# A change to a kernel

A Trainium2 kernel in Tile. Each change is traced through the code before it is run; then its result is given, and at the end why.

## The inputs

From the reference program:

~~~python
D_MODEL = 2048
BATCH = 1
SEQ = 256
DEPTH = 4
N_MIXERS = 3
EPS = 1e-6
BLOCK = 128
NEG_INF = -1e30
N_BUCKETS = 32
MAX_DISTANCE = 128
N_BIAS_HEADS = 32
MEM_LEN = 256
MEM_HEADS = 4
MEM_HEAD_DIM = 256
MEM_WIDTH = MEM_HEADS * MEM_HEAD_DIM
SELF_WIDTH = D_MODEL
BRANCH_WIDTH = SELF_WIDTH + MEM_WIDTH
A_HEADS = 16
A_Q_LORA = 1536
A_KV_LORA = 512
A_NOPE = 128
A_ROPE = 64
A_V = 128
ROPE_THETA = 10000.0
A_IN = A_Q_LORA + A_KV_LORA + A_ROPE + MEM_WIDTH + BRANCH_WIDTH
B_HEADS = N_BIAS_HEADS
B_KV_HEADS = 4
B_HEAD_DIM = 64
IDX_HEADS = 16
IDX_DIM = 64
IDX_TOPK_MAX = 256
B_IN = (B_HEADS * B_HEAD_DIM + 2 * B_KV_HEADS * B_HEAD_DIM + IDX_HEADS * IDX_DIM
        + IDX_DIM + IDX_HEADS + MEM_WIDTH + BRANCH_WIDTH)
C_HEADS = N_BIAS_HEADS
C_KV_HEADS = 4
C_HEAD_DIM = 64
WINDOW = 128
C_IN = C_HEADS * C_HEAD_DIM + 2 * C_KV_HEADS * C_HEAD_DIM + MEM_WIDTH + BRANCH_WIDTH
N_A = (DEPTH + 2) // 3
N_B = (DEPTH + 1) // 3
N_C = DEPTH // 3
_drawn_inputs = setup_inputs
def setup_inputs(seed: int = 0) -> dict:
    key = jax.random.key(seed)
    ks = jax.random.split(key, 16)
    nrm = jax.random.normal
    f32 = jnp.float32
    return {
        "x": nrm(ks[0], (BATCH, SEQ, D_MODEL), f32),
        "mem": nrm(ks[1], (BATCH, MEM_LEN, D_MODEL), f32),
        "norm_in": 1.0 + 0.02 * nrm(ks[2], (DEPTH, D_MODEL), f32),
        "final_norm": 1.0 + 0.02 * nrm(ks[3], (D_MODEL,), f32),
        "mem_norm": 1.0 + 0.02 * nrm(ks[4], (D_MODEL,), f32),
        "rel_bias": 0.2 * nrm(ks[5], (N_BUCKETS, N_BIAS_HEADS), f32),
        "w_in_a": nrm(ks[6], (N_A, D_MODEL, A_IN), f32) * D_MODEL ** -0.5,
        "a_q_norm": 1.0 + 0.02 * nrm(ks[7], (N_A, A_Q_LORA), f32),
        "w_uq": nrm(ks[8], (N_A, A_Q_LORA, A_HEADS * (A_NOPE + A_ROPE)), f32) * A_Q_LORA ** -0.5,
        "a_kv_norm": 1.0 + 0.02 * nrm(ks[9], (N_A, A_KV_LORA), f32),
        "w_ukv": nrm(ks[10], (N_A, A_KV_LORA, A_HEADS * (A_NOPE + A_V)), f32) * A_KV_LORA ** -0.5,
        "w_in_b": nrm(ks[11], (N_B, D_MODEL, B_IN), f32) * D_MODEL ** -0.5,
        "w_in_c": nrm(ks[12], (N_C, D_MODEL, C_IN), f32) * D_MODEL ** -0.5,
        "c_sinks": nrm(ks[13], (N_C, C_HEADS), f32),
        "w_mem_kv": nrm(ks[14], (DEPTH, D_MODEL, 2 * MEM_WIDTH), f32) * D_MODEL ** -0.5,
        "w_out": nrm(ks[15], (DEPTH, BRANCH_WIDTH, D_MODEL), f32) * BRANCH_WIDTH ** -0.5,
    }
def setup_inputs(seed=0):
    import zlib
    import numpy as np
    out = dict(_drawn_inputs(seed))
    spreads = {}
    factors = {'norm_in': 3.601,
     'final_norm': 2.943,
     'mem_norm': 8.0,
     'a_q_norm': 8.0,
     'a_kv_norm': 8.0,
     'c_sinks': 5.247}
    for name, (base, spread) in spreads.items():
        noise = np.random.default_rng([zlib.crc32(name.encode()), seed]).standard_normal(out[name].shape)
        drawn = base * np.exp(spread * noise) if base else spread * noise
        out[name] = __import__('jax').numpy.asarray(drawn.astype(out[name].dtype))
    for name, factor in factors.items():
        out[name] = (out[name] * factor).astype(out[name].dtype)
    return out
~~~

## The kernel

This version passes the check below. Parts that the changes do not touch are left out, as marked.

~~~python
import math
from contextlib import ExitStack
import concourse.bass as bass
import concourse.tile as tile
from concourse import mybir
from concourse._compat import with_exitstack
F32 = mybir.dt.float32
F32R = mybir.dt.float32r
I32 = mybir.dt.int32
AF = mybir.ActivationFunctionType
OP = mybir.AluOpType
AX = mybir.AxisListType
P = 128
# ... lines 14 to 24 left out
BACK, USE, WBACK, WAIT = 4, 11, 3, 10
# ... lines 26 to 36 left out
def kernel_body(ctx: ExitStack, tc: tile.TileContext, a: dict, out: bass.AP,
# ... lines 38 to 48 left out
    def tmp(name, n=512, dt=F32):
        return wk.tile([P, n], dt, name=name, tag=f"t{n}", bufs=4)
# ... lines 51 to 55 left out
    def copy_act(o, i, scale=1.0):
        inst = nc.scalar.activation(o, i, AF.Copy, scale=scale)
        if pinned:
            tc.keep_in_program_order(inst)
# ... lines 60 to 63 left out
    def late(inst):
        behind = newest.get(inst.ins.engine)
        if behind is not None:
            tc.add_manual_dep(inst.ins, behind.name,
                              mybir.DependencyInfo(mybir.DependencyClass.NoSync, mybir.DependencyReason.DATA),
                              reason="behind the newest weights")
    def split(hi, lo, src):
        copy_act(hi, src)
        nc.vector.tensor_sub(lo, src, f32(hi))
    def late_copy(o, i, scale=1.0):
        late(nc.scalar.activation(o, i, AF.Copy, scale=scale))
    def late_split(hi, lo, src):
        late_copy(hi, src)
        late(nc.vector.tensor_sub(lo, src, f32(hi)))
    xc = cst.tile([P, 4, 2, 512], F32, name="xc")
    def x_part(t, c0, n):
        return xc[:, c0 // 512, t, c0 % 512:c0 % 512 + n]
# ... lines 81 to 93 left out
    mft = [Features(a["l_mem"], c, **(dict(tag="gT", bufs=2) if c == 3 else {})) for c in range(4)]
# ... lines 95 to 105 left out
    for _ in range(WARM):
# ... lines 107 to 115 left out
    def late_constants():
# ... lines 117 to 124 left out
        nc.vector.tensor_scalar(nsink, nsink, -1.0, None, op0=OP.mult)
# ... lines 126 to 144 left out
    def not_before(col):
        tc.keep_in_program_order(nc.gpsimd.tensor_copy(small("tick", 1), col))
    def rsqrt_mean(dst, ssq, n):
        m = ssq.shape[-1]
        v = small("rv", m)
        nc.vector.tensor_scalar(v, ssq, 1.0 / n, EPS, op0=OP.mult, op1=OP.add)
        i0 = small("ri", m, I32)
        nc.vector.tensor_scalar(i0, v.bitcast(I32), 1, None, op0=OP.arith_shift_right)
        i1 = small("rj", m, I32)
        nc.vector.tensor_scalar(i1, i0, -1.0, float(0x5F3759DF), op0=OP.mult, op1=OP.add)
        y = i1.bitcast(F32)
        for it in range(3):
            u = small("ru", m)
            nc.vector.scalar_tensor_tensor(u, y, -0.5, y, op0=OP.mult, op1=OP.mult)
# ... lines 159 to 161 left out
            nc.vector.scalar_tensor_tensor(y2, w, 1.5, y, op0=OP.add, op1=OP.mult)
            y = y2
    def spread(dst, cols):
        pr = misc("spr")
        dg = tmp("dg")[:, :S]
        for t in range(2):
            nc.vector.tensor_scalar(dg[:, t * P:(t + 1) * P], ident, cols[:, t:t + 1], None, op0=OP.mult)
        dr_ = tmp("dgr", dt=F32R).rearrange("p (v c) -> p v c", v=2)
# ... lines 170 to 173 left out
    def to_features(dst, t, src, gcol, n=4):
# ... lines 175 to 177 left out
        xg = tmp("xg")
# ... lines 179 to 184 left out
    def weighted_parts(dst, src, k, gcol):
        g = gvec[:, gcol + k:gcol + k + 1]
        copy_act(dst[:, 0, k, :], src[:, k, :], scale=g)
        nc.vector.scalar_tensor_tensor(dst[:, 1, k, :], src[:, k, :], g, f32(dst)[:, 0, k, :],
                                       op0=OP.mult, op1=OP.subtract)
    def square_sum(col, src):
        junk = tmp("junk")
        return nc.scalar.activation(junk[:, :src.shape[-1]], src, AF.Square, accum_out=col)
    def stage(w, k0, m, cols, each=None):
# ... lines 194 to 205 left out
        else:
            c0, r, step, off, width = cols
            for k in range(m):
                nc.sync.dma_start(dst[:, k, :].rearrange("p (r c) -> p r c", r=r),
                                  src[:, k, c0:c0 + r * step].rearrange("p (r c) -> p r c", r=r)
                                  [:, :, off:off + width])
        return wr, n
    steps = []
# ... lines 214 to 225 stand in the diff
                continue
            room[0] -= cost
            jobs.remove(job)
            run()
    def in_turn(pieces, then=None, cost=1):
        pieces = list(pieces)
        def one():
            pieces.pop(0)()
            if pieces:
                after(0, one, cost)
# ... lines 236 to 243 stand in the diff
                steps.pop(0)
    def other_work():
        tick()
        advance()
    def turn_blocks(et, m0, src, step=1):
        n = src.shape[-1] // P
        nc.vector.transpose(et[:, :, m0:m0 + step * (n - 1) + 1:step, :],
                            src.rearrange("p (m j c) -> p j m c", j=4, c=32))
    def turned(src, et=None):
        et = tmp("et") if et is None else et
        turn_blocks(et.rearrange("p (j m c) -> p j m c", j=4, c=32), 0, src)
        return et
    def put(ets, d=None):
        u, n = len(ets), ets[0].shape[-1] // 4
        if d is None:
            d = dr.tile([u, 4, 32, 4, n], F32, name="turned", tag=f"turned{u * n}", bufs=6)
        for t, et in enumerate(ets):
            weight_op(nc.gpsimd.dma_start(d[t].rearrange("i p j n -> (i p) (j n)"), et))
        return d
    def get(dst, d):
        n = d.shape[-1]
        for j in range(4):
            inst = nc.gpsimd.dma_start(dst[32 * j:32 * j + 32].rearrange("p (i n) -> p i n", n=n),
                                       d[:, :, :, j, :].rearrange("t i p n -> p (t i) n"))
# ... lines 268 to 278 stand in the diff
    def pq_tile():
        return act.tile([P, 8, 4, 32], F32, name="fq", tag="pq", bufs=PQ)
    def from_rows(acc):
        return put([turned(acc[:, t, :]) for t in range(2)])
    def gained(dst, gcol, n=4):
        def use(t):
            def two(m0):
                for m in range(m0, m0 + 2):
                    g = gvec[:, gcol + m:gcol + m + 1]
                    src = t[:, :, m, :]
                    hi, lo = (dst[:, v, m, :].rearrange("p (u c) -> p u c", c=32) for v in range(2))
                    late_copy(hi, src, scale=g)
                    late(nc.vector.scalar_tensor_tensor(lo, src, g, f32(hi), op0=OP.mult, op1=OP.subtract))
            return [lambda m=m: two(m) for m in range(0, n, 2)],
        return use
# ... lines 294 to 300 left out
    def exact_parts(hi, lo):
        late_split(hi, lo, f32(lo))
    def parts_of(wr, c0, n):
        wh = wp.tile([P, 512], F32R, name="wh", tag="wh", bufs=WS)
        wl = wp.tile([P, 512], F32R, name="wl", tag="wl", bufs=WS)
        inst = nc.scalar.activation(wh[:, :n], wr[:, c0:c0 + n], AF.Copy)
# ... lines 307 to 309 left out
        weight_op(nc.vector.tensor_sub(wl[:, :n], wr[:, c0:c0 + n], f32(wh)[:, :n]))
        return wh, wl
    def rows_by(xt, kts, w, k0, cols, name, prepare=None, each=None, exact_first=False):
        pair = ps.tile([P, 2, 512], F32, name=f"acc_{name}", tag="acc", bufs=2)
        acc = [pair[:, t, :] for t in range(2)]
        for s in range(0, kts, ST):
# ... lines 316 to 318 left out
            for k in range(m):
                if prepare:
                    prepare(s + k)
                wh, wl = parts_of(wr, k * n, n)
                q = xt[(s + k) // 4]
                seq = [(t, v, w_) for t in range(2) for v, w_ in ((0, wh), (0, wl), (1, wh))]
                if exact_first:
                    seq.sort(key=lambda z: z[2] is wl)
                for n_, (t, v, w_) in enumerate(seq):
                    later = [z for z in seq[n_ + 1:] if z[0] == t]
                    inst = nc.tensor.matmul(acc[t][:, :n], q[:, v, (s + k) % 4, t * P:(t + 1) * P], w_[:, :n],
# ... lines 330 to 336 stand in the diff
        acc = [pair[:, 0, :], pair[:, 1, :]] + [misc(f"acc_{name}") for _ in tiles[2:]]
        n = tiles[-1][0] + tiles[-1][1]
        per, each = ST * 512 // n, 512 // n
        for s in range(0, kts, per):
            m = min(per, kts - s)
            wr, _ = stage(w, s, m, (c0, n))
            other_work()
            for k2 in range(0, m, each):
# ... lines 345 to 355 left out
    class Norm:
# ... lines 357 to 360 left out
        def chunk(self, c):
            q = act.tile([P, 2, 4, S], F32R, name="xT", tag="xT", bufs=4)
            self.at.append(q)
# ... lines 364 to 367 left out
        def first_chunk(self, c):
# ... lines 369 to 372 left out
            for _ in range(12):
                yield True
            q = act.tile([P, 2, 4, S], F32R, name="xT", tag="xT", bufs=4)
            self.at.append(q)
            for k in range(4):
                pinned.append(c)
# ... lines 379 to 389 left out
        def finish(self):
            s2 = small("xs2", 2)
            nc.vector.tensor_reduce(s2, self.ss.rearrange("p (t c) -> p t c", t=2), AX.X, OP.add)
# ... lines 393 to 395 left out
            nc.vector.tensor_scalar(self.neg, self.rstd, -1.0, None, op0=OP.mult)
            self.hcol = small("xh", 2, bufs=3)
            nc.vector.tensor_scalar(self.hcol, self.rstd, 0.5, None, op0=OP.mult)
            if kinds[self.layer] == 1:
                self.half = wk.tile([P, S], F32, name="half", tag="half", bufs=1)
                spread(self.half, self.hcol)
        def col(self, which, t):
            return getattr(self, which)[:, t:t + 1]
    mk = [[dr.tile([2, 4, 32, 4, P], F32, name=f"mk{i}{p}") for p in range(2)] for i in range(depth)]
    mv = [[dr.tile([P, 2, 2, 512], F32R, name=f"mv{i}{p}") for p in range(2)] for i in range(depth)]
    def memory():
# ... lines 407 to 427 left out
        def row_squares(c):
            for t in range(2):
                late(square_sum(mss[:, t * 4 + c:t * 4 + c + 1], mrow[c][:, t, :]))
        def row_scales():
            s2 = small("ms2", 2)
            nc.vector.tensor_reduce(s2, mss.rearrange("p (t c) -> p t c", t=2), AX.X, OP.add)
            rsqrt_mean(mrstd, s2, D)
            nc.vector.tensor_scalar(m16, mrstd, 0.0625, None, op0=OP.mult)
        def values(i, p_, acc):
            v = [act.tile([P, 2, 512], F32R, name="mv", tag="aux", bufs=AUX) for z in range(2)]
            for t in range(2):
                sc = mrstd[:, t:t + 1]
                copy_act(v[0][:, t, :], acc[:, t, :], scale=sc)
                nc.vector.scalar_tensor_tensor(v[1][:, t, :], acc[:, t, :], sc, f32(v[0])[:, t, :],
                                               op0=OP.mult, op1=OP.subtract)
            for z in range(2):
                nc.gpsimd.dma_start(mv[i][p_][:, z], v[z])
        def keys(i, p_, acc):
            ets = []
            for t in range(2):
                z = tmp("z")
                copy_act(z, acc[:, t, :], scale=m16[:, t:t + 1])
                ets.append(turned(z))
            put(ets, mk[i][p_])
        mrow = []
        def rows_between(k):
            if k % 2 == 1 and 3 <= k < 11:
                mrow.append(memory_rows((k - 3) // 2))
        for i in range(depth):
            w = a["w_mem_kv"][i]
            for p_ in range(2):
                begins = i == p_ == 0
                if begins:
                    pinned.append(0)
# ... lines 462 to 464 left out
                    for t in range(2):
                        copy_act(raw[:, t, :], acc[:, t, :])
# ... lines 467 to 469 left out
                if begins:
                    for c in range(4):
                        after(1 + c, lambda c=c: row_squares(c))
                    after(5, row_scales)
                    after(6, lambda acc=acck: keys(0, 0, acc))
                    after(7, lambda: values(0, 0, raw))
                else:
                    keys(i, p_, acck)
# ... lines 478 to 480 left out
                    late_constants()
                    bias_tables()
                if 1 <= step < 5:
                    steps.append(nm.first_chunk(step - 1))
    def transposed(dst, srcs, c0=0):
        for i0 in range(0, len(srcs), 4):
            i1 = min(len(srcs), i0 + 4)
            tp = misc("tr", F32R)
# ... lines 489 to 507 stand in the diff
                                  o.rearrange("p (m u c) -> p m u c", m=2, c=32),
                                  gT[:, :, j:j + 2, :].rearrange("p u m c -> p m u c")))
        y3 = yt.rearrange("p (a b) -> p a b", a=2)
        late_split(y[:, 0, j:j + 2, :], y[:, 1, j:j + 2, :], y3)
    class Part:
        def __init__(self):
            self.y = self.ready = None
# ... lines 515 to 517 left out
            return self.y
        place = dict(tag="y", bufs=2)
        def gated(self, job):
            if self.ready is None:
                return after(1, lambda: self.gated(job), 2)
            if self.ready > now[0]:
                return after(self.ready - now[0], lambda: self.gated(job), 2)
            job()
            self.finished()
        done = False
        def key_parts(self):
            in_turn(lambda u=u: exact_parts(self.k[:, 0, u:u + 4], self.k[:, 1, u:u + 4]) for u in (0, 4))
        written = 0
        def finished(self):
            self.written += 1
            self.done = self.written == 2
        def finish(self):
            while not self.done:
                tick()
            return self.y
    def normalized(e, r, n):
        copy_act(e[:, :n], e[:, :n], scale=r)
    def spare(i, name, dt=F32):
# ... lines 541 to 543 left out
    def attend(o, v, pT):
        for n_, (l, r_) in enumerate(((v[0], pT[0]), (v[0], pT[1]), (v[1], pT[0]))):
            inst = nc.tensor.matmul(o, l, r_, start=n_ == 0, stop=False)
            if n_ == 0:
                late(inst)
        nc.tensor.matmul(o[:, P:], v[2], pT[2], start=False, stop=True)
    def masked_softmax(score, scale):
# ... lines 551 to 553 left out
        for b in range(2):
# ... lines 555 to 561 left out
            nc.vector.tensor_tensor_reduce(u[:, :n], sp[:, :n], bias, -1.0, BIG,
                                           op0=OP.add, op1=OP.min, accum_out=mn[:, b:b + 1])
            e = wk.tile([P, S], F32, name="e", tag="e", bufs=4)
            ms = small("ms", 2)
            nc.vector.tensor_mul(ms[:, :1], mn[:, b:b + 1], scale[0][:, b:b + 1])
            nc.scalar.activation(e[:, :n], u[:, :n], AF.Exp, bias=ms[:, :1],
                                 scale=scale[1][:, b:b + 1], accum_out=sm[:, b:b + 1])
            es.append(e)
# ... lines 570 to 574 left out
        return put([et])
    def quarter_softmax(score, bias, quarters, nsk):
        mn, sm = small("mn", 2), small("sm", 2)
        for i, (r, k0, e) in enumerate(quarters):
# ... lines 579 to 583 left out
            nc.vector.tensor_tensor_reduce(at, sp[:, :n], at, -1.0, nsk if nsk is not None else BIG,
                                           op0=OP.add, op1=OP.min, accum_out=mn[:, i:i + 1])
            nc.scalar.activation(e, at, AF.Exp, bias=mn[:, i:i + 1], scale=-1.0, accum_out=sm[:, i:i + 1])
        rc = small("rc", 2)
        if nsk is not None:
            d = small("sd", 2)
            nc.vector.tensor_scalar(d, mn, nsk, None, op0=OP.subtract)
            e2 = small("se", 2)
            nc.scalar.activation(e2, d, AF.Exp)
            s3 = small("sa", 2)
            nc.vector.tensor_add(s3, sm, e2)
            nc.vector.reciprocal(rc, s3)
        else:
# ... lines 597 to 602 stand in the diff
        def __init__(self, nm, i, w, mq0, g0, part, behind, wait=0):
            super().__init__()
            self.nm = nm
            if part == 1:
                self.place = dict(tag="big3")
            pin = tc.keep_in_program_order if part == 0 else None
# ... lines 609 to 614 stand in the diff
                    if pin is not None:
                        pin(inst)
                self.k = act.tile([P, 2, 8, 4, 32], F32R, name="kn", tag="kn", bufs=1)
                get(flat_of(self.k[:, 1]), mk[i][part])
                after(6 if part == 0 or wait else 8, self.key_parts, 1)
            after(BACK if part == 0 else 11 + (6 if wait else 0), keys)
            acc = rows_by(nm.at, 16, w, 0, (mq0 + part * 512, 512), "mq")
            def queries(t):
                self.q, halves = row_parts(t)
                def scores():
                    for h in range(2):
# ... lines 626 to 634 stand in the diff
            for b in range(2):
                sp = misc("msp")
                sps.append(sp)
                n_ = 0
                for m in (2 * h, 2 * h + 1):
                    qh, ql = (z[:, m, b * P:(b + 1) * P] for z in self.q)
                    for l, r in ((qh, k[:, 0, :, m, :]), (qh, k[:, 1, :, m, :]), (ql, k[:, 0, :, m, :])):
                        inst = nc.tensor.matmul(sp[:, :S], l, r, start=n_ == 0, stop=n_ == 5)
                        if n_ == 0:
                            late(inst)
                        n_ += 1
                nc.vector.tensor_reduce(mx[:, b:b + 1], sp[:, :S], AX.X, OP.max)
            ms = small("ms", 2)
            nc.vector.tensor_mul(ms, mx, nm.neg)
            for b in range(2):
                e = wk.tile([P, S], F32, name="e", tag="e", bufs=4)
                nc.scalar.activation(e, sps[b][:, :S], AF.Exp, bias=ms[:, b:b + 1], scale=nm.col("rstd", b),
                                     accum_out=sm[:, b:b + 1])
                es.append(e)
            r = small("rc", 2)
            nc.vector.reciprocal(r, sm)
            et = squares(4)
            for b in range(2):
                normalized(es[b], r[:, b:b + 1], S)
                turn_blocks(et.rearrange("p (j m c) -> p j m c", j=4, c=32), b, es[b], 2)
            d = put([et])
            def back():
                pL = weights_tile()[:, :512]
                get(f32(pL), d)
                after(WAIT - WBACK, lambda: self.weighted(h, pL), 3)
            after(WBACK, back)
        def weighted(self, h, pL):
            pH = weights_tile()[:, :512]
            exact_parts(pH, pL)
# ... lines 669 to 671 left out
            for j in range(2):
# ... lines 673 to 675 left out
                for n_, (l, r_) in enumerate(seq):
                    inst = nc.tensor.matmul(o[:, j * S:(j + 1) * S], l, r_, start=n_ == 0, stop=n_ == 5)
                    if n_ == 0:
                        late(inst)
            self.gated(lambda: gated(self.out(), o, self.gT, 2 * h))
    def rope(dst, src, ts, n):
        m = dst.shape[1]
        q = A_ROPE // 2
        rot = tmp("rot")[:, :m * n * A_ROPE].rearrange("p (t h d) -> p t h d", t=m, h=n)
        def table(of, c0, c1):
            return of[:, ts, None, c0:c1].to_broadcast([P, m, n, c1 - c0])
# ... lines 687 to 690 left out
    class Latent:
        def __init__(self, nm, i, j):
# ... lines 693 to 695 left out
            self.g0 = self.mq0 + MEMW
        def first(self):
# ... lines 698 to 702 left out
            for t in range(2):
                copy_act(rows_[:, t, :288], acc1[:, t, :288], scale=nm.col("rstd", t))
# ... lines 705 to 707 left out
            for t in range(2):
                copy_act(rows_[:, t, 288:], acc2[:, t, :224], scale=nm.col("rstd", t))
                square_sum(ks[:, t:t + 1], rows_[:, t, :])
                raw = tmp("krw")
                copy_act(raw[:, :A_ROPE], acc2[:, t, 224:288], scale=nm.col("rstd", t))
# ... lines 713 to 722 left out
            ets = []
            for t in range(2):
                copy_act(rows_[:, t, :], rows_[:, t, :], scale=kvr[:, t:t + 1])
                ets.append(turned(rows_[:, t, :]))
            features(put(ets), aux_tile, gained(self.cT[3], 56 + j * 4))
            cs = small("css", 8, bufs=2)
            for c in range(3):
# ... lines 730 to 732 left out
                features(from_rows(acc), aux_tile, gained(self.cT[c], 32 + j * 12 + 4 * c))
            c2 = small("cs2", 2)
            nc.vector.tensor_reduce(c2, cs.rearrange("p (t c) -> p t c", t=2)[:, :, :3], AX.X, OP.add)
# ... lines 736 to 743 left out
            self.scale = small("qs", 2, bufs=2), small("qsn", 2, bufs=2)
            for z, sg in zip(self.scale, (1.0, -1.0)):
                nc.vector.tensor_scalar(z, qr, sg * (A_NOPE + A_ROPE) ** -0.5, None, op0=OP.mult)
        def last_of_first(self):
            return f32(self.kr)[:, 0, :1]
        def rotary(self, g):
            acc = rows_by(self.cT[:3], 12, a["w_uq"][self.j], 0, (g * 768, 8, 192, A_NOPE, A_ROPE), "qr")
            ets = []
            for t in range(2):
                z = tmp("qz")
                rope(z.rearrange("p (t h d) -> p t h d", t=1, h=8),
                     acc[:, t, :].rearrange("p (t h d) -> p t h d", t=1, h=8), slice(t, t + 1), 8)
                ets.append(turned(z))
            def use(zs):
                self.qr = [act.tile([P, 4, S], F32R, name="qrT", tag="aux", bufs=AUX) for z in range(2)]
                def piece(z, h, main, low):
                    hi, lo = (self.qr[z][rows, h::2, :].rearrange("p m (u c) -> p m u c", c=32)
                              for rows in (main, low))
                    src = zs[main, :, 2 * z:2 * z + 2, :].rearrange("p u m c -> p m u c")
                    late_split(hi, lo, src)
                return [lambda z=z, of=of: piece(z, *of) for z in range(2)
                        for of in ((0, slice(0, 64), slice(64, P)), (1, slice(64, P), slice(0, 64)))],
            features(put(ets), pq_tile, use)
        def part(self, g):
            return LatentPart(self, g)
    class LatentPart(Part):
        def __init__(self, of, g):
            super().__init__()
            self.of, j = of, of.j
            wq, wkv = a["w_uq"][j], a["w_ukv"][j]
# ... lines 774 to 779 stand in the diff
            after(BACK, keys)
            if g % 2 == 0:
                of.rotary(g)
            acc = rows_by(of.cT[:3], 12, wq, 0, (g * 768, 4, 192, 0, A_NOPE), "qn")
            def queries(t):
                self.q, halves = row_parts(t)
                def scores():
                    for h in range(4):
                        after(1 + 2 * h, lambda h=h: self.weights(h), 3)
                return halves, scores
            features(from_rows(acc), pq_tile, queries)
            v = act.tile([P, 2, 512], F32R, name="va", tag="aux", bufs=AUX)
            vf = spare(g % 2, "vf")
            acc = rows_by(of.cT[3:], 4, wkv, 0, (g * 1024, 4, 256, A_NOPE, A_NOPE), "va")
            copy_act(vf, acc[:, 1, :])
            split(v[:, 0, :], v[:, 1, :], acc[:, 0, :])
            self.v = v[:, 0], v[:, 1], vf
            self.g = g
# ... lines 798 to 803 stand in the diff
                qs = qr[:, h, b * P:(b + 1) * P]
                if b == 0:
                    seq = [(qh, k[:, :, :4, h, :]), (ql, k[:, :, :4, h, :]), (qs, kr[:, :, :P])]
                else:
                    seq = [(qh, k[:, 0, :, h, :]), (qh, k[:, 1, :, h, :]), (ql, k[:, 0, :, h, :]),
                           (qs, kr[:, 0, :]), (qs, kr[:, 1, :])]
                for n_, (l, r_) in enumerate(seq):
                    inst = nc.tensor.matmul(sp[:, :S], l, r_, start=n_ == 0, stop=n_ == len(seq) - 1)
                    if n_ == 0:
                        late(inst)
                return sp
            d = masked_softmax(score, self.of.scale)
            def back():
                pT = weights_tile()
                get(f32(pT)[:, :384], d)
                after(WAIT - WBACK, lambda: self.weighted(h, pT), 1 + h % 2 * 2)
            after(WBACK, back)
        def weighted(self, h, pT):
            pH = pT[:, 384:].rearrange("p (m i c) -> p m i c", i=4, m=2)
            pL = pT[:, :384].rearrange("p (i m c) -> p m i c", i=4, m=3)
            exact_parts(pH, pL[:, :2])
# ... lines 825 to 829 left out
            if h % 2 == 1:
                self.gated(lambda: gated(self.out(), o, self.gT, h - 1))
    class Grouped:
        def __init__(self, nm, i, sparse):
# ... lines 834 to 837 left out
            self.g0 = self.mq0 + MEMW
        def first(self):
# ... lines 840 to 846 left out
            ks = tmp("ks").rearrange("p (t c) -> p t c", t=2)
            for t in range(2):
                sc = nm.col("rstd", t)
                copy_act(ks[:, t, :], acc[:, t, :S], scale=sc)
                copy_act(self.v[:, t, :], acc[:, t, S:], scale=sc)
# ... lines 852 to 854 left out
            if self.sparse:
                steps.append(self.select())
            else:
                self.half_values()
        def half_values(self):
# ... lines 860 to 862 left out
            copy_act(self.vh[:64, 0, :], self.v[:64, 1, :])
            copy_act(self.vh[64:, 1, :], self.v[:64, 0, :] if self.sparse else self.v[64:, 0, :])
        def last_of_first(self):
            return self.iw[:, 16:17] if self.sparse else self.nm.rstd[:, :1]
        def dup(self, dst, src, n):
            s3 = src.rearrange("p (g d) -> p g d", g=n)
            for g0 in range(0, n, 2):
                m = min(2, n - g0)
                hl = tmp("hl", dt=F32R)[:].rearrange("p (g v e d) -> p g v e d", g=2, v=2, e=2)
                for d in range(2):
                    split(hl[:, :m, 0, d, :], hl[:, :m, 1, d, :], s3[:, g0:g0 + m])
                transposed(lambda i0, i1: dst(2 * g0 + i0, 2 * g0 + i1),
                           [hl[:, g, v].rearrange("p a b -> p (a b)")
                            for g in range(m) for v in range(2)])
        def select(self):
# ... lines 878 to 881 left out
            for h0 in range(0, 16, 4):
                tiles = [(0, P, 64), (P, P, 64)] + ([(S, 80, 0)] if h0 == 12 else [])
                acc, more = columns_of(nm.at, 16, w, 2560 + h0 * 64, tiles, "iq")
                z = tmp("zi")[:, :384].rearrange("p (j c) -> p j c", j=2)
                copy_act(z, acc[:, :, 192:384])
                nc.vector.tensor_add(z, z, acc[:, :, :192])
                for h, main, low in ((0, slice(0, 64), slice(64, P)), (1, slice(64, P), slice(0, 64))):
                    for b, rows in ((0, slice(0, 64)), (1, slice(64, 192))):
                        dst = iqT[b][:, h0 + h:h0 + 4:2, :]
                        copy_act(dst[main], z[main, :, rows])
# ... lines 892 to 898 left out
        def indexer_keys(self, ikd, iw, acc):
            nm = self.nm
            z = tmp("z")[:, :S]
            copy_act(z[:80], acc[:80, S:])
# ... lines 903 to 906 left out
            for t in range(2):
                copy_act(iw[:, t * 16:(t + 1) * 16], tp[:, t * P + 64:t * P + 80], scale=nm.col("rstd", t))
                nc.vector.tensor_scalar(iw[:, t * 16:(t + 1) * 16], iw[:, t * 16:(t + 1) * 16],
                                        nm.col("rstd", t), 0.25, op0=OP.mult, op1=OP.mult)
            zs = tmp("zs")[:, :S]
            nc.vector.scalar_tensor_tensor(zs[:64], z[:64], 2.0, nm.half[:64], op0=OP.mult, op1=OP.mult)
            for rows in (slice(0, 64), slice(64, P)):
                copy_act(ikd[rows, 0, :], zs[:64])
                nc.vector.tensor_sub(ikd[rows, 1, :], zs[:64], f32(ikd)[:64, 0, :])
        def selection(self, iqT, ikd, iw, iw2):
            for b in range(2):
# ... lines 918 to 922 left out
                for h in range((8, 16)[b]):
                    sp = misc("isp")
                    rl = wk.tile([P, S], F32, name="rl", tag="e", bufs=4)
                    if b == 0:
                        nc.tensor.matmul(sp[:, :S], iqT[0][:, 2 * h:2 * h + 2, :].rearrange("p h c -> p (h c)"),
                                         ikd[:, :, :P], start=True, stop=True)
                        lo = tmp("isl")[:, :S]
                        copy_act(lo[:, :P], sp[:, P:S])
                        nc.vector.tensor_add(lo[:, :P], lo[:, :P], sp[:, :P])
                        nc.scalar.activation(rl[:, :n], lo[:, :P], AF.Relu, scale=0.125)
                        c = iw2[:, h:h + 1]
                    else:
# ... lines 935 to 937 left out
                        nc.scalar.activation(rl[:, :n], sp[:, :n], AF.Relu, scale=0.125)
                        c = iw[:, 16 + h:17 + h]
                    if h == 0:
                        nc.vector.tensor_scalar(sco[0][:, :n], rl[:, :n], c, None, op0=OP.mult)
                    else:
                        nc.vector.scalar_tensor_tensor(sco[1 - cur][:, :n], rl[:, :n], c,
                                                       sco[cur][:, :n], op0=OP.mult, op1=OP.add)
                        cur = 1 - cur
                    yield True
                if b == 0:
                    even = tmp("isl")[:, :S]
# ... lines 949 to 958 left out
                for r in (1, 2, 3)[b:2 * b + 1]:
                    q, n = slice(r % 2 * 64, r % 2 * 64 + 64), (r + 1) * 64
                    for v in range(2):
                        for e in range(2):
                            at, q0 = 64 * v + 32 * e, q.start + 32 * v
                            nc.vector.tensor_scalar(self.sel[r][at:at + 32], sco[cur][q0:q0 + 32, :n], -2e38, NEG,
                                                    op0=OP.is_gt, op1=OP.mult)
            self.half_values()
        def part(self, g):
            return GroupedPart(self, g)
    class GroupedPart(Part):
        def __init__(self, of, g):
# ... lines 971 to 985 left out
            after(18, biases)
            acc = rows_by(nm.at, 16, of.w, 0, (g * 512, 512), "q")
            ets = []
            for t in range(2):
                z = tmp("z")
                nc.vector.tensor_scalar(z, acc[:, t, :], nm.col("hcol", t), 0.25, op0=OP.mult, op1=OP.mult)
                ets.append(turned(z))
            def queries(t):
# ... lines 994 to 996 left out
                    src = t[main, :, 2 * z:2 * z + 2, :].rearrange("p u j c -> p u (j c)")
                    late_split(hi, lo, src)
                def scores():
                    while steps:
                        advance()
                    self.pTs = {}
                    self.ets = act.tile([P, 3, 640], F32, name="ets", tag="big2")
                    for n in range(8):
# ... lines 1005 to 1011 stand in the diff
            def score(r, k0, n):
                sp = misc("sp")
                qb = q[half][:, odd, 2 * r:2 * r + 2].rearrange("p v j c -> p (v j c)")
                late(nc.tensor.matmul(sp[:, :2 * n], qb, of.k[:, g, :, k0:k0 + n], start=True, stop=True))
                return sp
            def bias(r, k0, k1):
                c0 = (3 - r) * 64
                bh = bm[:, half * 2 + odd, c0 + k0:c0 + k1]
# ... lines 1020 to 1027 left out
            flat_et = self.ets[:, (2 * half + odd) % 3]
# ... lines 1029 to 1052 left out
            d = put([flat_et])
            def back():
                pT = wk.tile([P, 4, 5, 32], F32, name="pT2", tag="pT", bufs=PT)
                self.pTs[half, odd] = pT
                get(flat_of(pT), d)
                if len(self.pTs) == 4:
                    after(WAIT - WBACK, self.weighted, 2)
            after(WBACK, back)
        def weighted(self):
# ... lines 1062 to 1079 left out
            self.gated(lambda: in_turn((lambda half=half: self.write(os, half) for half in (1, 0)),
                                       self.finished, 2))
        def write(self, os, half):
            y, gT = self.out(), self.gT
            j = half * 2
            yt = tmp("yt")
            late(nc.vector.tensor_mul(yt.rearrange("p (j u c) -> p j u c", j=2, u=8),
                                      os[half].rearrange("p (u j c) -> p j u c", u=8, j=2),
                                      gT[:, :, j:j + 2, :].rearrange("p u j c -> p j u c")))
            late_split(y[:, 0, j:j + 2, :], y[:, 1, j:j + 2, :], yt.rearrange("p (a b) -> p a b", a=2))
    def last_out(w, part, y):
# ... lines 1091 to 1096 left out
        def add(c0, n, t, acc, col):
            xs = x_part(t, c0, n)
            inst = nc.vector.tensor_add(xs, xs, acc)
            return inst.ins, square_sum(f4[:, t * 5 + col:t * 5 + col + 1], xs).ins
        def weigh(engine, c0, n, t):
            cs = slice(c0, c0 + n)
            return engine.tensor_mul(xg[t][:, cs], x_part(t, c0, n), fg[:, cs])
# ... lines 1104 to 1109 left out
        def summed(t, n):
            ss = small("fss", 1)
            pin(nc.vector.tensor_reduce(ss, f4[:, t * 5:t * 5 + n], AX.X, OP.add))
            return ss
        def shares(ss):
            e, h = small("fe", 1), small("fh", 1)
            pin(nc.vector.tensor_scalar(e, ss, 1.0 / D, EPS, op0=OP.mult, op1=OP.add))
            pin(nc.vector.tensor_scalar(h, ss, -0.5 / D, -0.5 * EPS, op0=OP.mult, op1=OP.add))
            return e, h
        def rsqrt_of(col, e, h):
            q = small("fq", 1)
            pin(nc.scalar.activation(q, col, AF.Sqrt, bias=e, scale=1.0 / D))
            v = small("fv", 1)
            pin(nc.vector.tensor_scalar(v, col, -0.5 / D, h, op0=OP.mult, op1=OP.add))
# ... lines 1124 to 1126 left out
            pin(nc.vector.scalar_tensor_tensor(u, r, v, r, op0=OP.mult, op1=OP.mult))
            r2 = small("fy", 1)
            inst = nc.vector.scalar_tensor_tensor(r2, u, 1.5, r, op0=OP.add, op1=OP.mult)
            pin(inst)
            return r2, inst
        def write(t, r, pieces):
            for e, c0, c1 in pieces:
                piece = xg[t][:, c0:c1]
                if e == 0:
                    nc.vector.tensor_scalar(piece, piece, r, None, op0=OP.mult)
                    nc.sync.dma_start(ov[t][:, c0:c1], piece)
                else:
                    copy_act(piece, piece, scale=r)
                    nc.scalar.dma_start(ov[t][:, c0:c1], piece)
# ... lines 1141 to 1148 left out
        for c in range(2):
            acc = rows_by([y], 4, w, part * 4, (c * 512, 512), "wo")
            for t in range(2):
                add(c * 512, 512, t, acc[:, t, :], c)
        pin(nc.scalar.activation(warm, warm, AF.Sqrt))
        pairs = [ps.tile([P, 2, 512], F32, name="acc_wo2", tag="acc", bufs=2) for c in range(2)]
        acc = [p_[:, c, :] for p_ in pairs for c in range(2)] + [misc("acc_wo2")]
# ... lines 1156 to 1163 left out
        for t in range(2):
            for c in range(2):
                weigh(nc.vector, c * 512, 512, t)
        for c in range(2):
            add(1024 + c * 512, 512, 0, acc[c], 2 + c)
            if c == 1:
                e, h = shares(summed(0, 3))
            pin(weigh(nc.vector, 1024 + c * 512, 512, 0))
        r, inst = rsqrt_of(f4[:, 3:4], e, h)
        write(0, r, ((0, 0, 1024), (1, 1024, 2048)))
        add(1024, 512, 1, acc[2], 2)
        weigh(nc.vector, 1024, 512, 1)
        add(1536, S, 1, acc[3][:, :S], 3)
        weigh(nc.vector, 1536, S, 1)
        ss = summed(1, 4)
        with tc.issue_after(inst.ins):
            add(1536 + S, S, 1, acc[4][:, :S], 4)
        e, h = shares(ss)
        pin(weigh(nc.vector, 1536 + S, S, 1))
# ... lines 1183 to 1186 left out
    def split_ahead(w, part):
        pin = tc.keep_in_program_order
        def load(n):
            q = wk.tile([P, 2, P], F32R, name="hl", tag="hl", bufs=2)
            m = n // 2
            k, c0 = part * 4 + m // 2 % 4, 1024 + m // 8 * 512 + m % 2 * S + n % 2 * P
            pin(nc.gpsimd.dma_start(f32(q)[:, 1, :], w[k * P:(k + 1) * P, c0:c0 + P]))
            return q
        ahead = load(0)
        for _ in range(8):
            yield True
        for n in range(32):
            q = ahead
            if n < 31:
                ahead = load(n + 1)
            pin(nc.scalar.activation(q[:, 0, :], f32(q)[:, 1, :], AF.Copy))
            pin(nc.vector.tensor_sub(q[:, 1, :], f32(q)[:, 1, :], f32(q)[:, 0, :]))
            for _ in range(2):
# ... lines 1205 to 1211 stand in the diff
    copies = [(v, g) for v in range(2) for g in range(4)]
    for i in range(depth):
        kind = kinds[i]
        mixer = Latent(nm, i, kinds[:i].count(0)) if kind == 0 else Grouped(nm, i, kind == 1)
        mixer.first()
        if i == depth - 1:
            steps.append(split_ahead(a["w_out"][i], 5))
        nxt = Norm(i + 1) if i + 1 < depth else None
        def w_out(part, y, last):
            for c in range(4):
                acc = rows_by([y], 4, a["w_out"][i], part * 4, (c * 512, 512), "wo")
# ... lines 1223 to 1231 left out
        for n_, part in enumerate(order):
            if part >= 4:
                job = Memory(nm, i, mixer.w, mixer.mq0, mixer.g0, part - 4, mixer.last_of_first(),
                             4 if kind == 0 and part == 5 else 0)
            else:
                job = mixer.part(part)
            pending.append((part, job))
            if kind == 0 and part == 5:
                pending[-2][1].gate()
            if kind != 0 or part != 3:
                job.gate()
            while len(pending) > (1 if kind == 0 or part == order[-1] else 2) and part != order[-2]:
# ... lines 1244 to 1263 left out
def _laid_out(inputs):
    import numpy as np
    def features(v):
        return np.asarray(v)[0].T.reshape(D // P, P, S).transpose(1, 0, 2)
# ... lines 1268 to 1273 left out
    return {"l_bias": bias, "l_sinks": sinks, "l_x": features(inputs["x"]), "l_mem": features(inputs["mem"]), "l_norms": norms.T}
# ... lines 1275 to 1296 left out
~~~

## The check

Each version is built for the chip and then run in the instruction-level simulator with its race detector on. The run must end, and the outputs must be finite and agree with the reference within bounds. A version can fail by a data race, a semaphore race, a deadlock, NaN or inf, wrong values, a read of memory that it has not written, or a refusal by the build. The simulator fills memory that was never written with NaN and refuses most reads of bytes that still belong to an earlier tile. Tile gives a tile its slot at its first write; tiles of one tag take their slots in the order in which the code first writes them, while other ready work may be reordered; a deadlock over slots is found when the kernel is built. The race detector takes semaphore waits and drains, with what follows from them, as order. Queue order serves between TensorE's matmuls and transposes, except in the row-tile case below; on another engine it does not order a compute instruction's write after an earlier compute instruction's read, whatever the distance. It also counts as data races, when nothing orders them, two engines on one PSUM bank and 32-partition quadrant, reads included; two matmuls from different row tiles of one tiling mode into one bank and quadrant; and two Pool instructions in which different Q7 cores both read or both write the same 16 partitions, the cores being counted from each operand's start partition. A wait on an engine's compute instruction covers its earlier compute instructions. Most reads of SBUF or PSUM bytes last written under another tensor's name are refused, padding included.

## Change 1, to the kernel above

~~~diff
--- before.py
+++ after.py
@@ -214,12 +214,13 @@
     jobs = []
     now = [0]
     busy_until = [0]
+    heavy = [1]
     room = [0]
     def after(n, job, cost=0):
         jobs.append((now[0] + n, cost, job))
     def tick():
         now[0] += 1
-        room[0] = min(2, room[0] + (1 if busy_until[0] - 2 < now[0] <= busy_until[0] else 2))
+        room[0] = min(2, room[0] + 2 - (busy_until[0] - 2 < now[0] <= busy_until[0]) * heavy[0])
         for job in sorted((j for j in jobs if j[0] <= now[0]), key=lambda j: j[0]):
             due, cost, run = job
             if cost and room[0] <= 0:
@@ -236,8 +237,9 @@
             elif then is not None:
                 then()
         one()
-    def evictions():
+    def evictions(name):
         busy_until[0] = now[0] + 4
+        heavy[0] = {"q": 2, "g": 0, "wo": 0.5}.get(name, 1)
     def advance():
         for _ in range(2):
             if steps and next(steps[0], None) is None:
@@ -268,11 +270,11 @@
             late(inst)
     def flat_of(t):
         return f32(t).rearrange("p u m c -> p (u m c)")
-    def features(d, tile, use):
+    def features(d, tile, use, wait=0):
         def back():
             t = tile()
             get(flat_of(t), d)
-            after(USE - BACK, lambda: in_turn(*use(t)), 1)
+            after(USE - BACK + wait, lambda: in_turn(*use(t)), 1)
         after(BACK, back)
     def aux_tile():
         return act.tile([P, 8, 4, 32], F32, name="fa", tag="aux", bufs=AUX)
@@ -330,7 +332,7 @@
                                             start=s + k == 0 and v == 0 and w_ is wh,
                                             stop=s + k == kts - 1 and not later)
                 weight_op(inst)
-        evictions()
+        evictions(name)
         return pair
     def columns_of(xt, kts, w, c0, tiles, name):
         pair = ps.tile([P, 2, 512], F32, name=f"acc_{name}", tag="acc", bufs=2)
@@ -489,19 +491,40 @@
             for i in range(i0, i1):
                 nc.tensor.transpose(tp[:, (i - i0) * P:(i - i0 + 1) * P], srcs[i], identr)
             copy_act(dst(i0, i1), f32(tp)[:, :(i1 - i0) * P].rearrange("p (j c) -> p j c", c=P)[:, :, c0:])
-    def gate(nm, w, c0, part):
+    def gate(nm, w, c0, part, at_once=False):
         acc = rows_by(nm.at, 16, w, 0, (c0, 512), "g")
+        def gate_tile():
+            return act.tile([P, 8, 4, 32], F32, name="gT", tag="gT", bufs=2)
+        if at_once:
+            ets = []
+            for t in range(2):
+                hz, th = tmp("hz"), tmp("th")
+                copy_act(hz, acc[:, t, :], scale=nm.col("hcol", t))
+                nc.scalar.activation(th, hz, AF.Tanh)
+                nc.vector.scalar_tensor_tensor(hz, th, 1.0, hz, op0=OP.add, op1=OP.mult)
+                ets.append(turned(hz, th))
+            part.gT = gate_tile()
+            d = put(ets)
+            after(BACK, lambda: get(flat_of(part.gT), d))
+            part.ready = now[0] + USE
+            return
+        part.gT = gate_tile()
+        hz = flat_of(part.gT).rearrange("p (t c) -> p t c", t=2)
+        for t in range(2):
+            copy_act(hz[:, t, :], acc[:, t, :], scale=nm.col("hcol", t))
         ets = []
-        for t in range(2):
-            hz, th = tmp("hz"), tmp("th")
-            copy_act(hz, acc[:, t, :], scale=nm.col("hcol", t))
-            nc.scalar.activation(th, hz, AF.Tanh)
-            nc.vector.scalar_tensor_tensor(hz, th, 1.0, hz, op0=OP.add, op1=OP.mult)
-            ets.append(turned(hz, th))
-        part.gT = act.tile([P, 8, 4, 32], F32, name="gT", tag="gT", bufs=2)
-        d = put(ets)
-        after(BACK, lambda: get(flat_of(part.gT), d))
-        part.ready = now[0] + USE
+        def weigh(t):
+            th = tmp("th")
+            ets.append(th)
+            late(nc.scalar.activation(th, hz[:, t, :], AF.Tanh))
+            late(nc.vector.scalar_tensor_tensor(hz[:, t, :], th, 1.0, hz[:, t, :], op0=OP.add, op1=OP.mult))
+        def turn(t):
+            turned(hz[:, t, :], ets[t])
+            if t == 1:
+                d = put(ets)
+                after(BACK, lambda: get(flat_of(part.gT), d))
+                part.ready = now[0] + USE - 2
+        after(4, lambda: in_turn(lambda n=n: (weigh, turn)[n % 2](n // 2) for n in range(4)), 1)
     def gated(y, o, gT, j):
         yt = tmp("yt")
         late(nc.vector.tensor_mul(yt.rearrange("p (m u c) -> p m u c", m=2, c=32),
@@ -597,6 +620,7 @@
             nc.vector.reciprocal(rc, sm)
         for i, (_, _, e) in enumerate(quarters):
             copy_act(e, e, scale=rc[:, i:i + 1])
+    key_users = [0]
     def weights_tile():
         return wk.tile([P, 640], F32R, name="pT", tag="pT", bufs=PT)
     class Memory(Part):
@@ -609,6 +633,9 @@
             if part == 0:
                 not_before(behind)
             def keys():
+                if key_users[0]:
+                    return after(1, keys)
+                key_users[0] = 2
                 self.v = [act.tile([P, 2, 512], F32R, name="mvr", tag="aux", bufs=AUX) for z in range(2)]
                 for z in range(2):
                     inst = nc.gpsimd.dma_start(self.v[z], mv[i][part][:, z])
@@ -626,9 +653,10 @@
                         after(1 + wait + (2 - part) * h, lambda h=h: self.weights(h), 3)
                 return halves, scores
             features(from_rows(acc), pq_tile, queries)
-            self.gate = lambda: gate(nm, w, g0 + 2048 + part * 512, self)
+            self.gate = lambda: gate(nm, w, g0 + 2048 + part * 512, self, part == 1)
         def weights(self, h):
             nm, k = self.nm, self.k
+            key_users[0] -= 1
             es = []
             mx, sm = small("mn", 2), small("sm", 2)
             sps = []
@@ -774,6 +802,9 @@
             acc = rows_by(of.cT[3:], 4, wkv, 0, (g * 1024, 4, 256, 0, A_NOPE), "kn")
             d = from_rows(acc)
             def keys():
+                if key_users[0]:
+                    return after(1, keys)
+                key_users[0] = 4
                 self.k = act.tile([P, 2, 8, 4, 32], F32R, name="kn", tag="kn", bufs=1)
                 get(flat_of(self.k[:, 1]), d)
                 after(USE - BACK, self.key_parts, 1)
@@ -798,6 +829,7 @@
             self.gate = lambda: gate(of.nm, of.w, of.g0 + g * 512, self)
         def weights(self, h):
             k, kr, qr = self.k, self.of.kr, self.of.qr[self.g % 2]
+            key_users[0] -= 1
             def score(b):
                 sp = misc("sp")
                 qh, ql = (z[:, h, b * P:(b + 1) * P] for z in self.q)
@@ -1005,7 +1037,7 @@
                         after(1 + n, lambda n=n: self.weights(n // 4, n // 2 % 2, n % 2), 2 + n % 2)
                 return [lambda z=z, of=of: piece(z, *of) for z in range(2)
                         for of in ((0, slice(0, 64), slice(64, P)), (1, slice(64, P), slice(0, 64)))], scores
-            features(put(ets), pq_tile, queries)
+            features(put(ets), pq_tile, queries, 1)
             self.gate = lambda: gate(nm, of.w, of.g0 + g * 512, self)
         def weights(self, half, odd, second):
             of, g, bm, q = self.of, self.g, self.bm, self.q
@@ -1205,7 +1237,7 @@
                 yield True
             m, c0 = n // 2, n % 2 * P
             pin(nc.gpsimd.dma_start(split_w[m // 4][:, m % 4, :, c0:c0 + P], q))
-            for _ in range(3):
+            for _ in range(6):
                 yield True
     nm = Norm(0)
     memory()
~~~

### Trace

**1. Hunks in order.**
- Scheduler: `heavy` scales how much `room` a tick adds. `evictions(name)` sets it to 2 for "q", 0 for "g", 0.5 for "wo", otherwise 1.
- `features` gains `wait`, which delays the `use` job.
- `rows_by` passes its name on.
- `gate`: the old path remains under `at_once`. The new path parks scaled rows in `part.gT` (tag `gT`, 2 slots), then weighs and turns them in four later jobs (tag `t512`, 4 slots).
- `key_users` holds `keys` back in `Memory` and `LatentPart` (tag `kn`, 1 slot; tag `aux`). Both `weights` methods decrement it.
- `Memory` passes `part == 1` as `at_once`.
- Grouped `features(..., 1)`.
- `split_ahead` yields 6 times per block instead of 3.

**2. The room arithmetic.** `room[0] + 2 - (bool) * heavy[0]` gives +0 per tick after "q", +2 after "g", +1.5 after "wo" and +1 otherwise, capped at 2. Can +0 starve the jobs for ever? `busy_until` is `now + 4`, and the window is `now+2 < tick <= now+4`, so at most two ticks per call add nothing. `finish` ticks without calling `evictions`, so the window runs out. The names "g", "wo" and "q" are those given to `rows_by`; `columns_of` keeps whatever call stands in its unseen tail. If that tail called `evictions()` without an argument it would raise, but the tail is left out. The diff changes the definition and the one call it shows, and no printed line shows another.

**3. Shapes in the new gate.** `gT` is `[P, 8, 4, 32]` F32, and `flat_of` gives `[P, 1024]`. The rearrange with t=2 gives `[P, 2, 512]`. `copy_act(hz[:, t, :], acc[:, t, :], ...)` moves 512 fp32 from one PSUM bank to SBUF on ScalarE. Tanh reads `hz[:, t, :]` into `th` `[P, 512]`. `scalar_tensor_tensor` has two SBUF inputs, both starting at partition 0, so the Trainium skill's quadrant warning does not apply. The output equals input 1 exactly, element for element, as in the old in-place form. The value is (tanh(h)+1)·h, unchanged.

**4. Run of the four pieces.** n=0 is weigh(0), n=1 turn(0), n=2 weigh(1), n=3 turn(1). `ets` gets th0 at n=0, and `turned(hz[:, 0, :], ets[0])` at n=1 overwrites th0 after its only reader. n=3 does the same for th1, then `put(ets)`. Both entries are present by then. Is the lambda's n bound? `lambda n=n` binds it; `in_turn` makes a list first. `get(flat_of(part.gT), d)` four ticks later overwrites all 1024 columns. The earlier reads of `hz` by the transposes are accesses to the same tile, and Tile orders the DMA's write after them. The reads are under the tile's own name.

**5. Can `gated` read `gT` before the get, and so read unturned rows?** `part.ready` remains `None` until turn(1). `if self.ready is None: return after(1, ...)` holds the job. Then ready = now+9, and the get is traced at now+4. Code order is therefore get, then read, and Tile orders them. In the `at_once` path the numbers are the old ones.

**6. Slots of tag `gT`.** The first write moves from the get to the gate's eviction. For kinds other than 0 the loop keeps two jobs pending, so a third gate can be written in code while the first part still owes its `gated` reads. Is that a cycle? The third gate's copies wait for the first part's reads, and its put is a `weight_op` on the Pool queue. The first part's `get(flat_of(pT), d)` ends in `late`, so if it is traced after that put, it sits behind it. Then the put waits for the copies, the copies for the reads, the reads for the get, and the get for the put. The order is decided by tick counts: the put comes at least 7 ticks after the gate (due at +4, then one piece per tick). The first part's last get must be traced before then. `ST`, `order` and the loop's remaining lines are left out, so the count cannot be formed. With "g" at `heavy` 0, jobs get full room directly after a gate, which pulls the older part's work forward. This remains possible, not shown.

**7. Acc pairs with that slot.** A waiting gate copy holds its `acc` pair; there are 2. At `order[-2]` no job is finished, so the last part's rows follow at once. The `at_once` gate of `Memory` part 1 does not touch `gT` until its get, so its acc pair is freed independently. Which part stands at `order[-2]` is unseen.

**8. Tag `t512`, 4 slots.** th0 lives from weigh(0) until the put. If a Grouped eviction (z, et, z, et: four tiles) fell between weigh(0) and weigh(1), its tiles and th0 would share the four slots, with th1 fifth in line. weigh(0) is due at +4 and weigh(1) two ticks later at the earliest. If `room` holds none of these jobs up, an eviction lands there only if a "q" call ends after 4 or 5 ticks with nothing between. `from_rows` takes only two tiles, which fit beside th0. The number of ticks in a 16-step call depends on `ST`, left out. Again open, on timing.

**9. `key_users`.** `LatentPart`: set to 4, and `weights(h)` runs for h = 0..3, so 4→0. `Memory`: set to 2, and h = 0, 1, so 2→0. The first `keys` finds 0 and proceeds. Later ones retry every tick, and `finish` ticks, so progress continues. The decrement precedes the matmuls in the same call, so the score reads are traced before the next `keys` can write `kn`. That closes order on the single slot.

**10. Could `weights` outrun a deferred `keys`?** Nothing makes `weights` wait for `self.k`. Latent: keys normally fall 4 ticks after the "kn" rows and key parts 7 later. Queries come 11 ticks after the later "qn" rows, plus pieces. The margin is the "qn" rows, plus `rotary` for even g. A previous part's last weights come at about qn end + 20. The next part's keys follow the previous part's "va" and gate, `finish` of the older part, four "wo" calls and "kn", comparable or more. A long deferral is unlikely in steady state.

**11. `split_ahead`.** 32 blocks with 2+6 yields plus 8 make 264 against 168. At two per tick that is 132 ticks against 84. Only a depth-3 layer carries it, with six parts, which spans more ticks than that by rough count. The lines that drain it before `last_out` are left out.

**12. Weighing.** Dataflow, shapes, operands and values close in the printed lines. What stays open is build-time slot deadlock over `gT` or `t512`, dependent on unseen tick counts. No printed line makes it certain, and `at_once` keeps one memory gate off the early slot. The riskiest new access is parking unturned rows in `gT`; it is closed by `if self.ready is None` with `part.ready` set only in turn(1). The forecast is a pass, with deadlock as the main alternative.

Verdict before the run: it passes the check (chance of passing: 62 in 100).

### Result

The version read memory that it had not written, or went out of bounds.

~~~text
RuntimeError: Attempt to read data for sbuf tensor kn_8718 (id: 2003) accessed memory that's potentially conflicting with
  - kn_7996 (line 808, id: 1833)
~~~

## Trying a fix

The message names a read through kn_8718 of bytes still under kn_7996, allocated at line 808, `LatentPart`'s `self.k`. The reader's class is not named. `kn` has one slot. `get` writes only `self.k[:, 1]`; `self.k[:, 0]` is first written by `key_parts`, later. The added `return after(1, keys)` postpones `keys`, and thereby `key_parts`, but queries keep their own ticks, so `weights` likely reads `k[:, 0, ...]` first: the race that step 10 raised and called unlikely. `key_users` orders a new tile behind old readers, never new readers behind `key_parts`. A repair must supply that order in both holders, `Memory` and `LatentPart`. Holding `scores` is preferable to retrying each `weights(h)`, since equal due times could swap heads.

~~~diff
--- before.py
+++ after.py
@@ -550,5 +550,9 @@
         done = False
         def key_parts(self):
-            in_turn(lambda u=u: exact_parts(self.k[:, 0, u:u + 4], self.k[:, 1, u:u + 4]) for u in (0, 4))
+            in_turn((lambda u=u: exact_parts(self.k[:, 0, u:u + 4], self.k[:, 1, u:u + 4]) for u in (0, 4)),
+                    self.has_keys)
+        keyed = False
+        def has_keys(self):
+            self.keyed = True
         written = 0
         def finished(self):
@@ -650,4 +654,6 @@
                 self.q, halves = row_parts(t)
                 def scores():
+                    if not self.keyed:
+                        return after(1, scores)
                     for h in range(2):
                         after(1 + wait + (2 - part) * h, lambda h=h: self.weights(h), 3)
@@ -816,4 +822,6 @@
                 self.q, halves = row_parts(t)
                 def scores():
+                    if not self.keyed:
+                        return after(1, scores)
                     for h in range(4):
                         after(1 + 2 * h, lambda h=h: self.weights(h), 3)
~~~

`keyed` turns true only after both pieces of `key_parts`, so every score matmul is traced after both halves of its tile are written, and the heads keep their order. `finish` ticks, so the retries end. The new risk is that delayed scores hold their query tiles longer; with `AUX`, `PQ` and `ST` left out, a slot or queue deadlock cannot be excluded, nor can the `gT` cycle of step 6. A pass is somewhat more likely. Chance of passing: 62 in 100.

The patched version passed the check.

The run bears out that the scores must follow both pieces of `key_parts`; the patch cures that order in both holders. The slot deadlock that the forecast feared did not appear. It gives up a little freedom: all heads wait from `scores`, even where the keys would be ready by the first `weights`. Neither guard was tested alone, the reader's class stays unshown, and the patched version was not run on a chip.

## Why change 1 failed

The deciding rule comes from the checker's statement: most reads of bytes that still belong to an earlier tile are refused, so each byte that such a reader takes has to be written under the new tile's name by an instruction traced before that reader. Here `weights` reads both halves of `self.k`, so all of `key_parts` has to come first. Before the change only a lead in ticks gave that order: `keys` ran at its fixed tick. On a chip, matmuls would take an earlier part's high keys and give wrong scores; the code settles this, though it was not run.

The trace in hindsight. Step 10 went wrong. It asked "Could `weights` outrun a deferred `keys`?", wrote "Nothing makes `weights` wait for `self.k`", and then closed on "A long deferral is unlikely in steady state". No tick count supports that. It mentioned "key parts 7 later", but its question tested the wrong event, `keys`: what must precede `weights` is the end of `key_parts`, in `LatentPart` at least 7 ticks after `keys`, with one more piece to follow. Key parts fall due 11 ticks after the "kn" put and queries 11 after the "qn" put, so the two delays cancel, and every retry cuts straight into the lead that the rows between them give. How many retries the failing part made is not shown.

Step 10 also left out `Memory`, whose key parts are due, without a retry, 10, 19 or 23 ticks after its constructor reaches that line.

Step 9 holds only for the older tile's readers; it says nothing of the new tile's writes, so its "That closes order on the single slot" claims too much. Step 12's claim that dataflow closes contradicts step 10, and its riskiest access, `gT`, was not the one that failed. The slot deadlocks left open in steps 6 and 8 did not appear: the changed program reached the simulator, and the patched version passed.

To carry over. When a change lets a producer job postpone itself in a tick-driven trace, check that each consumer is traced after the producer's writes that it reads, either by a test or by being started from them; a consumer kept at a fixed tick can be traced before those writes.
